# A change to a kernel

A Trainium2 kernel in raw Bass. Each change is traced through the code before it is run; then its result is given, and at the end why.

## The inputs

From the reference program:

~~~python
D_MODEL = 1024
BATCH = 1
SEQ = 1024
DEPTH = 1
N_MIXERS = 2
EPS = 1e-6
GDN_QK_HEADS = 8
GDN_V_HEADS = 16
GDN_HEAD_DIM = 128
GDN_CONV = 4
GDN_CHUNK = 64
GDN_QK_W = GDN_QK_HEADS * GDN_HEAD_DIM
GDN_V_W = GDN_V_HEADS * GDN_HEAD_DIM
GDN_CONV_W = 2 * GDN_QK_W + GDN_V_W
GDN_IN = GDN_CONV_W + GDN_V_W + 2 * GDN_V_HEADS
NSA_HEADS = 16
NSA_GROUPS = 4
NSA_HPG = NSA_HEADS // NSA_GROUPS
NSA_HEAD_DIM = 64
NSA_CMP_LEN = 32
NSA_CMP_STRIDE = 16
NSA_SLC_LEN = 64
NSA_TOP_K = 8
NSA_WINDOW = 512
NSA_QBLOCK = 128
NSA_Q_W = NSA_HEADS * NSA_HEAD_DIM
NSA_KV_W = NSA_GROUPS * NSA_HEAD_DIM
NSA_IN = 2 * NSA_Q_W + 6 * NSA_KV_W + 3 * NSA_HEADS
REL_BUCKETS = 32
REL_MAX_DIST = 128
NEG_INF = -1e30
N_HEADS_A = 4
HEAD_DIM_A = 64
W_A = N_HEADS_A * 2 * HEAD_DIM_A
N_HEADS_B = 4
HEAD_DIM_B = D_MODEL // 8
W_B = N_HEADS_B * HEAD_DIM_B
CONV_W = 4
Q_BLOCK = 128
MLSTM_CHUNK = 64
N_IN = 4 * W_A + 5 * W_B + 2 * N_HEADS_B + 2 * D_MODEL
_drawn_inputs = setup_inputs
def setup_inputs(seed=0):
    out = dict(first_inputs(seed))
    for name, value in second_inputs(seed + 1).items():
        if name != "x":
            out[name + "_2"] = value
    return out
def setup_inputs(seed=0):
    import zlib
    import numpy as np
    out = dict(_drawn_inputs(seed))
    spreads = {}
    factors = {'ada_b': 3.06}
    for name, (base, spread) in spreads.items():
        noise = np.random.default_rng([zlib.crc32(name.encode()), seed]).standard_normal(out[name].shape)
        drawn = base * np.exp(spread * noise) if base else spread * noise
        out[name] = jnp.asarray(drawn.astype(out[name].dtype))
    for name, factor in factors.items():
        out[name] = (out[name] * factor).astype(out[name].dtype)
    return out
~~~

## The kernel

This version passes the check below. Parts that the changes do not touch are left out, as marked.

~~~python
from contextlib import ExitStack
import numpy as np
import concourse.bass as bass
from concourse import mybir
F32 = mybir.dt.float32
F32R = mybir.dt.float32r
ALU = mybir.AluOpType
ACT = mybir.ActivationFunctionType
AX = mybir.AxisListType.X
P = 128
D = 1024
T = 1024
KD = D // P
# ... lines 14 to 16 left out
QK_HEADS = 8
V_HEADS = 16
DH = 128
# ... lines 20 to 24 left out
HB = 4
TAPS = 4
NEG = -1.0e30
EXP_LN = "natural_log_exp_and_others"
def bc(ap, axis, n):
    ap = ap.unsqueeze(axis)
    shape = list(ap.shape)
    shape[axis] = n
    return ap.broadcast_to(shape)
def stage_norm(nc, ctx, io, keep):
    own = ExitStack()
    with own:
# ... lines 37 to 40 left out
        sem = nc.alloc_semaphore
# ... lines 42 to 99 left out
        def scalar(act):
            act.wait_ge(small_in, 48)
            nc.scalar.activation(cond[:], c_col[:], ACT.Silu).then_inc(cond_done, 1)
# ... lines 103 to 110 left out
            for i in range(2):
                nc.scalar.activation(rinv[:, i * HALF:(i + 1) * HALF], ps_ss[i][:], ACT.Ln,
                                     scale=1.0 / D, bias=keep["eps"][:, 0:1]).then_inc(ln_done, 1)
            act.wait_ge(ln_done, 2)
            nc.scalar.activation(rinv[:], rinv[:], ACT.Exp, scale=-0.5).then_inc(rinv_done, 1)
            for k in range(KD):
# ... lines 117 to 120 left out
                nc.scalar.activation(h[:, k % 3, :], x_sb[:, k, :], ACT.Identity,
                                     scale=gain[:, k:k + 1], bias=mod[:, k:k + 1]).then_inc(h_done, 1)
                act.wait_ge(h_done, k + 1)
                nc.scalar.activation(h_hi[:, k, :], h[:, k % 3, :], ACT.Copy).then_inc(hi_done, 1)
# ... lines 125 to 149 left out
        def vector(dve, split):
            def add_up(ring, landed, total, done, k):
                dve.wait_ge(landed[k % RING], 16 * (k // RING + 1))
                if k == 0:
                    nc.vector.tensor_scalar(total[:], ring[:, 0, :], cond[:, 0:1], None, ALU.mult).then_inc(done, 1)
                else:
                    dve.wait_ge(done, k)
                    nc.vector.scalar_tensor_tensor(total[:], ring[:, k % RING, :], cond[:, k:k + 1],
                                                   total[:], ALU.mult, ALU.add).then_inc(done, 1)
            def normed(k):
                nc.vector.tensor_tensor(x_sb[:, k, :], x_sb[:, k, :], rinv[:], ALU.mult).then_inc(xn_done, 1)
            def modulate(blocks, bank, part):
# ... lines 162 to 164 left out
                scale = mod[:, KD + blocks.start:KD + blocks.stop]
# ... lines 166 to 168 left out
                nc.vector.tensor_scalar_add(gain[:, blocks], scale, 1.0).then_inc(mod_done, 1)
# ... lines 170 to 184 left out
            modulate(slice(0, FIRST), ps_first, 0)
# ... lines 186 to 188 left out
            modulate(slice(FIRST, KD), ps_mod, 1)
# ... lines 190 to 197 left out
        def vector_gate(dve):
            dve.wait_ge(mod_ready, 3)
            nc.vector.tensor_tensor(keep["gate"][:], ps_gate[:, 0:KD], ada_b[:, 2 * KD:3 * KD], ALU.add
# ... lines 201 to 212 stand in the diff
        j, h = s[1:3]
# ... lines 214 to 227 stand in the diff
                behind.append((scale, ("norm",) + w))
    def send(n):
        nonlocal sent, behind
        for _ in range(min(n, len(slices) - sent)):
            s = slices[sent]
            if s[2:] == (0, 1):
                out.append(("split", s[1]))
            elif s[2:] == (0, 2):
                out.append(("weights", s[1]))
            out.append(s)
            sent += 1
            behind = [(n - 1, x) for n, x in behind]
            out.extend(x for n, x in sorted(behind, key=lambda e: e[0]) if n <= 0)
            behind = [(n, x) for n, x in behind if n > 0]
            if s[3] == KD - 1:
                finish(s)
    g = i - 1
    if i == 0:
        send(2 * 2 * KD)
        out.extend([("gcols",), ("bcast", 0), ("edge", 0)])
        for b in range(4):
            for what in ("decay", "dexp"):
                out.append((what, 0, b))
                send(4)
        send(len(slices))
        return out + [x for n, x in sorted(behind, key=lambda e: e[0])]
    if i == 1:
        out.append(("reset", 0))
        send(2)
        out.append(("queries", 0))
        for b in range(4):
            out.extend([("gram", 0, b), ("grammul", 0, b)])
            send(2)
        for b in range(4):
            out.extend([("vcols", 0, b), ("kcols", 0, b), ("vmul", 0, b), ("kmul", 0, b)])
            send(1)
    ahead = i < QK_HEADS
    out.append(("lanes_in",))
    send(AHEAD - sent)
    for q in range(LANE_STEPS):
        out.append(("lane", q))
        send(5)
# ... lines 270 to 276 stand in the diff
        out.append(("merge", q))
        send(4)
    if ahead:
        out.append(("dexp", i, 0))
# ... lines 281 to 298 left out
    send(len(slices))
    return out + [x for n, x in sorted(behind, key=lambda e: e[0])]
def stage_deltanet(nc, ctx, io, keep, norm):
    own = ExitStack()
    with own:
# ... lines 304 to 307 left out
        sem = nc.alloc_semaphore
        h_hi, h_lo, ident, ones = keep["h_hi"], keep["h_lo"], keep["ident"], keep["ones"]
        w_raw, w_hi, w_lo, tri, conv_w, adt = (keep[n] for n in ("w_raw", "w_hi", "w_lo", "tri", "conv_w", "adt"))
        pre = sb("pre", [P, 2, TAPS - 1 + T])
# ... lines 312 to 332 left out
        eg = sb("eg", [P, NT, V_HEADS])
        nbe = sb("nbe", [P, NT, V_HEADS])
# ... lines 335 to 338 left out
        p_mone, p_mtwo, p_turn, p_pre = ps("p_mone"), ps("p_mtwo"), ps("p_turn"), ps("p_pre")
        p_head = [ps("p_head0"), ps("p_head1")]
        p_query = [p_mone, p_mtwo]
        grow = vb[:].rearrange("p a b c -> p (a b c)")[:, 0:T]
# ... lines 343 to 349 stand in the diff
        half_done = sem("b_half"); evac_done = sem("b_evac"); conv_step = sem("b_conv")
        pad_set = sem("b_pad"); silu_done = sem("b_silu")
        nsq_done = sem("b_nsq"); nss_done = sem("b_nss"); nln = sem("b_nln"); nexp = sem("b_nexp"); nmul = sem("b_nmul")
        z_stored = sem("b_zst")
        g_act = sem("b_gact"); g_dve = sem("b_gdve"); g_pe = sem("b_gpe"); g_out = sem("b_gout")
        rows_in = sem("b_rows")
        diff_done = sem("b_diff"); mask_done = sem("b_mask"); decay_done = sem("b_decay"); dbeta_done = sem("b_dbeta")
        edge_dve = sem("b_edged"); edge_act = sem("b_edgea"); gl_done = sem("b_gl"); qexp = sem("b_qexp"); qd_done = sem("b_qd")
        gram_ready = sem("b_gram"); gram_used = sem("b_gramu")
        v_ready = sem("b_vr"); vb_done = sem("b_vb"); k_ready = sem("b_kr"); kd_done = sem("b_kd")
        relayed = sem("b_relay"); al_in = sem("b_alin"); eye_in = sem("b_eyein"); lane_done = sem("b_lane")
# ... lines 361 to 366 left out
        N_DIAG = 16 * (2 * NB - 1)
        N_ACT, N_DVE = 5, 4
        Uu = U[:].rearrange("p c a t -> p (c a) t")
# ... lines 370 to 376 stand in the diff
            return (NT * i + c) % SLOTS
        def gams(i, b):
            return gam[:, slot(i, 2 * b):slot(i, 2 * b) + 2]
        def job_bank(J, h):
# ... lines 381 to 388 stand in the diff
            return bank[lo:hi, 0:(n1 - n0) * w].rearrange("p (u t) -> p u t", t=w)
        with nc.Block() as block:
            @block.sync
            def _(sp):
# ... lines 393 to 404 left out
                for i in range(N_IT):
                    g = i - 1
                    for s in plans[i]:
                        if s[0] == "weights" and 2 < job(i, s[1]) + 2 < N_JOBS:
                            load(job(i, s[1]) + 2)
                        elif s[0] == "bcast":
                            if i == 0:
                                sp.wait_ge(g_dve, 11)
                                sp.wait_ge(g_act, 5)
                                sp.dma_start(io["grows"][0:V_HEADS, :], grow[0:V_HEADS, :]).then_inc(g_out, 16)
                                sp.dma_start(io["grows"][V_HEADS:2 * V_HEADS, :], grow[32:48, :]).then_inc(g_out, 16)
# ... lines 416 to 421 left out
                            for kind in range(2):
                                for a in range(2):
                                    r = kind * V_HEADS + 2 * i + a
                                    sp.dma_start(rows[:, kind, a, :], io["grows"][r:r + 1, :].broadcast_to([P, T])
                                                 ).then_inc(rows_in, 16)
                        elif s[0] == "grammul":
# ... lines 428 to 431 left out
                            for n in range(NB):
                                first = n * 2 * NT + 4 * b
                                sp.dma_start(io["a_lanes"][first:first + 4].rearrange("u s t -> s u t"),
# ... lines 435 to 457 left out
                                    "u t s -> t u s")).then_inc(diag_in, 16)
                            for n in range(NB):
                                sp.dma_start(Uu[blk(n), :, blk(n)], io["u_lanes"][n * 2 * NT:(n + 1) * 2 * NT].rearrange(
                                    "u s t -> s u t")).then_inc(diag_in, 16)
# ... lines 462 to 468 stand in the diff
                            sp.dma_start(io["o_scr"][2 * g:2 * g + 2, :, c * P:(c + 1) * P].rearrange("a p t -> p a t"),
                                         oT[:, c % 2]).then_inc(o_stored[c % 2], 16)
                sp.wait_ge(z_stored, 16 * V_HEADS)
                for q in range(2):
                    sp.wait_ge(o_stored[q], 16 * QK_HEADS * NT // 2)
            @block.gpsimd
            def _(pool):
                pool.wait_ge(norm["gate_set"], 7)
                nc.gpsimd.memset(U[:], 0.0).then_inc(u_zero, 1)
                nc.gpsimd.memset(TD[:], 0.0).then_inc(u_zero, 1)
                pool.wait_ge(cst, 48)
                for i in range(N_IT):
# ... lines 481 to 506 left out
            def _(act):
                def evac(J, h, func=ACT.Copy):
                    act.wait_ge(half_done, 2 * J + h + 1)
                    nc.scalar.activation(pre[:, J % 2, TAPS - 1 + h * HALF:TAPS - 1 + (h + 1) * HALF], job_bank(J, h)[:],
                                         func).then_inc(evac_done, 1)
                norm["scalar"](act)
                def first_tap(i, j):
                    nc.scalar.activation(conv_dst(i, j), pre[:, job(i, j) % 2, 0:T], ACT.Copy,
                                         scale=conv_w[:, i, j, 0:1]).then_inc(conv_step, 1)
# ... lines 516 to 519 left out
                evac(0, 0)
                evac(0, 1)
                act.wait_ge(evac_done, 2)
                nc.scalar.activation(gt0[0:48, :], pre[0:48, 0, TAPS - 1:], ACT.Identity, scale=adt[0:48, 2:3],
                                     bias=adt[0:48, 1:2]).then_inc(g_act, 1)
                evac(1, 0)
                evac(1, 1)
                act.wait_ge(evac_done, 4)
# ... lines 528 to 533 left out
                nc.scalar.activation(grow[0:16, :], gt0[0:16, :], ACT.Exp, scale=-1.0).then_inc(g_act, 1)
                for i in range(N_IT):
                    g = i - 1
                    for s in plans[i]:
                        if s[0] == "evac":
                            j, h = s[1:]
                            J = job(i, j)
                            if J == 1:
                                continue
                            if h == 0:
                                if J == 2:
# ... lines 545 to 555 stand in the diff
                                                 ).then_inc(g_act, 1)
                            act.wait_ge(g_act, 6)
                            nc.scalar.activation(eg[:], cols[:, :, 32:48], ACT.Exp).then_inc(g_act, 1)
                        elif s[0] == "tap" and s[2] == 0 and i + s[1]:
                            j = s[1]
                            act.wait_ge(evac_done, 2 * job(i, j) + 2)
# ... lines 562 to 570 left out
                        elif s[0] == "silu":
                            j = s[1]
                            act.wait_ge(conv_step, 16 * i + 4 * (j + 1))
                            nc.scalar.activation(conv_dst(i, j), conv_dst(i, j), ACT.Silu).then_inc(silu_done, 1)
# ... lines 575 to 584 left out
                        elif s[0] == "norm":
# ... lines 586 to 594 left out
                            nc.scalar.activation(nrm[m % 2], nrm[m % 2], ACT.Exp, scale=-0.5,
# ... lines 596 to 617 left out
                        elif s[0] == "merge":
                            q = s[1]
                            act.wait_ge(merge_ready, 4 * g + q + 1)
                            if q == 0:
                                act.wait_ge(nmul, 4 * min(i + 1, QK_HEADS))
                                nc.scalar.activation(PM[32:64, :, 0:BLK], grid(p_mone, 32, 64, BLK, 0, 16),
                                                     ACT.Copy).then_inc(merge_act, 1)
                            elif q == 1:
                                nc.scalar.activation(TD[32:64, :, 0:BLK], grid(p_turn, 32, 64, BLK, 0, 16),
                                                     ACT.Copy, scale=-1.0).then_inc(merge_act, 1)
                                nc.scalar.activation(Uu[0:32, :, 32:64], grid(p_turn, 0, 32, BLK, 0, 16),
                                                     ACT.Copy, scale=-1.0).then_inc(merge_act, 1)
                            elif q == 2:
                                nc.scalar.activation(PM[64:128, 0:8, :], grid(p_mone, 64, 128, 2 * BLK, 0, 8),
                                                     ACT.Copy).then_inc(merge_act, 1)
                            else:
                                nc.scalar.activation(Uu[0:64, 0:8, 64:128], grid(p_turn, 0, 64, 2 * BLK, 0, 8),
                                                     ACT.Copy, scale=-1.0).then_inc(merge_act, 1)
                        elif s[0] == "solve":
# ... lines 637 to 639 left out
                            for a in range(2):
                                act.wait_ge(solve_ready, 2 * m + a + 1)
                                nc.scalar.activation(vn[:, a, :], p_head[a][:, P:2 * P], ACT.Copy).then_inc(vn_done, 1)
                        elif s[0] == "write":
# ... lines 644 to 648 left out
                            nc.scalar.activation(oT[:, c % 2].rearrange("p a c -> p (a c)"), p_query[c % 2][:, 0:256],
                                                 ACT.Copy).then_inc(o_done, 1)
            @block.tensor
            def _(pe):
                def piece(J, h, k):
                    if h == 0 and k == 0:
                        pe.wait_ge(w_lo_done, J + 1)
                    if k == 0 and J >= 2:
# ... lines 657 to 664 stand in the diff
                    last = nc.tensor.matmul(bank, lo, h_hi[:, k, cut], start=False, stop=(k == KD - 1))
                    if k == KD - 1:
                        last.then_inc(half_done, 1)
# ... lines 668 to 672 left out
                for i in range(N_IT):
                    g = i - 1
                    for s in plans[i]:
                        if s[0] == "slice":
                            if job(i, s[1]) > 1:
                                piece(job(i, s[1]), s[2], s[3])
# ... lines 679 to 695 left out
                        elif s[0] == "gram":
# ... lines 697 to 700 left out
                            for t in range(2):
                                c = slice((2 * b + t) * P, (2 * b + t + 1) * P)
# ... lines 703 to 721 left out
                            last.then_inc(v_ready, 1)
                        elif s[0] == "kcols":
                            p, b = s[1:]
                            pe.wait_ge(nmul, 4 * (p + 1))
# ... lines 726 to 732 stand in the diff
                            last.then_inc(k_ready, 1)
                        elif s[0] == "merge":
                            q = s[1]
                            pe.wait_ge(merge_act, N_ACT * g + (0, 1, 2, 4)[q])
                            pe.wait_ge(merge_dve, N_DVE * g + q)
                            if q == 0:
# ... lines 739 to 742 left out
                                else:
                                    pe.wait_ge(kd_done, 4)
                                for u in range(2 * NT):
                                    for r, bank in enumerate((p_mone, p_mtwo)):
# ... lines 747 to 784 left out
                        elif s[0] == "write":
# ... lines 786 to 788 left out
                            pe.wait_ge(kd_done, 4 * (g + 1))
# ... lines 790 to 800 left out
            def _(dve):
# ... lines 802 to 810 left out
                for q in range(2):
                    nc.vector.memset(pre[:, q, 0:TAPS - 1], 0.0).then_inc(pad_set, 1)
# ... lines 813 to 819 left out
                def tap(i, j, q):
                    dst = conv_dst(i, j)
                    dve.wait_ge(conv_step, 16 * i + 4 * j + q)
                    nc.vector.scalar_tensor_tensor(dst, pre[:, job(i, j) % 2, q:q + T], conv_w[:, i, j, q:q + 1], dst,
# ... lines 824 to 828 left out
                for q in range(1, TAPS):
# ... lines 830 to 838 left out
                for t in range(NT):
                    c = slice(t * P, (t + 1) * P)
                    nc.vector.tensor_tensor_scan(grow[32:48, c], ones[32:48, :], gt1[32:48, c], 0.0,
                                                 ALU.mult, ALU.add).then_inc(g_dve, 1)
                for i in range(N_IT):
                    g = i - 1
                    for s in plans[i]:
                        if s[0] == "split" and 2 < job(i, s[1]) + 1 < N_JOBS:
                            split(job(i, s[1]) + 1)
# ... lines 848 to 873 left out
                        elif s[0] == "edge":
                            p = s[1]
                            dve.wait_ge(rows_in, 64 * (p + 1))
                            if p >= 1:
                                dve.wait_ge(kd_done, 4 * p)
# ... lines 879 to 909 left out
                        elif s[0] == "kmul":
# ... lines 911 to 915 left out
                            nc.vector.tensor_tensor(
                                kd[:, 2 * b:2 * b + 2],
                                bc(k_bank(p)[:, 0:256].rearrange("p (t c) -> p t c", t=2), 2, 2),
                                bc(edl[:, 2 * b:2 * b + 2, :], 3, P), ALU.mult).then_inc(kd_done, 1)
# ... lines 920 to 938 left out
                        elif s[0] == "merge":
                            q = s[1]
                            dve.wait_ge(merge_ready, 4 * g + q + 1)
                            if q == 0:
                                dve.wait_ge(nmul, 4 * min(i + 1, QK_HEADS))
# ... lines 944 to 984 left out
def stage_out(nc, io, keep, own):
    if True:
        def sb(name, shape, dt=F32):
            return own.enter_context(nc.sbuf_tensor(name, shape, dt))
        sem = nc.alloc_semaphore
        h_hi, h_lo, ones, eps, ident = (keep[n] for n in ("h_hi", "h_lo", "ones", "eps", "ident"))
        y2_hi = sb("y2_hi", [P, V_HEADS - KD - 2, T], F32R)
        y2_lo = sb("y2_lo", [P, V_HEADS - KD - 2, T], F32R)
# ... lines 993 to 1012 left out
        total = ob[:, 1:3, :]
# ... lines 1014 to 1026 left out
        steps = [(q, n) for q in range(len(CH_PASS)) for n in range(V_HEADS)]
        first_ch = [sum(CH_PASS[:q]) for q in range(len(CH_PASS))]
        def sync(sp, next_load):
# ... lines 1030 to 1038 left out
            for m in range(len(steps)):
                if m < V_HEADS:
# ... lines 1041 to 1043 left out
                    sp.dma_start(zb[:, m % 3, :], io["z_scr"][m]).then_inc(oz_in[m % 3], 16)
# ... lines 1045 to 1057 left out
        def scalar(act):
            def squares(k):
                act.wait_ge(both_set, 5)
                act.wait_ge(bank_used, 2 * (k + 1))
                for r in range(2):
                    if 2 <= k < KD - 1:
                        act.wait_ge(added, 2 * (k - 2) + r + 1)
                    elif k < 2:
                        act.wait_ge(ylo_done, V_HEADS)
                        act.wait_ge(ss_done, V_HEADS)
                    dst = total[:, r, :] if k == 0 else zb[:, r, :] if k == KD - 1 else sq[:, r, :]
                    nc.scalar.activation(dst, x1[:, k, :], ACT.Square,
                                         scale=(1.0 if r else both[:, k:k + 1])).then_inc(sq2, 1)
            nc.scalar.preload_act_table_set(EXP_LN)
            def square(n):
# ... lines 1073 to 1079 left out
            nc.scalar.activation(both[:], both[:], ACT.Exp, scale=0.5).then_inc(both_set, 1)
            square(0)
            for n in range(V_HEADS):
# ... lines 1083 to 1085 left out
                for i in range(2):
                    nc.scalar.activation(rinv[:, i * HALF:(i + 1) * HALF], p_ss[i][:], ACT.Ln,
                                         scale=1.0 / DH, bias=eps[:, 0:1]).then_inc(ln_done, 1)
                act.wait_ge(ln_done, 2 * n + 2)
                nc.scalar.activation(rinv[:], rinv[:], ACT.Exp, scale=-0.5).then_inc(rinv_done, 1)
                if n + 1 < V_HEADS:
                    square(n + 1)
                act.wait_ge(y_done, n + 1)
                nc.scalar.activation(y(0, n), zb[:, n % 3, :], ACT.Copy).then_inc(yhi_done, 1)
# ... lines 1095 to 1097 left out
            for i in range(2):
                nc.scalar.activation(rin2[:, i * HALF:(i + 1) * HALF], p_s2[i][:], ACT.Ln, scale=1.0 / D,
                                     bias=eps2[:, 0:1]).then_inc(ln2, 1)
            act.wait_ge(ln2, 2)
            nc.scalar.activation(rin2, rin2, ACT.Exp, scale=-0.5).then_inc(ri2, 1)
            for k in range(KD):
                act.wait_ge(hh, k + 1)
                nc.scalar.activation(h_hi[:, k, :], hn[k % 3], ACT.Copy).then_inc(hhi, 1)
                if k == 1:
                    act.wait_ge(y_done, V_HEADS)
                    act.wait_ge(ss2, 2)
                    for i in range(2):
                        nc.scalar.activation(rinv[:, i * HALF:(i + 1) * HALF], p_ss[i][:], ACT.Ln, scale=1.0 / D,
                                             bias=eps[:, 0:1]).then_inc(ln2, 1)
                if k == 2:
                    act.wait_ge(ln2, 4)
                    nc.scalar.activation(rinv[:], rinv[:], ACT.Exp, scale=-0.5).then_inc(ri2, 1)
            act.wait_ge(rt_ready, 1)
            for i in range(2):
                nc.scalar.activation(keep["rin_col"][:, 4 * i:4 * i + 4], p_ss[i][:, 0::P], ACT.Copy
# ... lines 1118 to 1120 left out
        def tensor(pe, next_pieces):
# ... lines 1122 to 1131 left out
            def final_sums(r, part):
                bank = (p_s2, p_ss)[r]
                src = (total, sq, zb)[part]
                if part == 0:
                    pe.wait_ge(added, 2 * (KD - 3) - 1 + r)
                    pe.wait_ge(ln_done, 2 * V_HEADS)
# ... lines 1138 to 1145 left out
            for m, (q, n) in enumerate(steps):
# ... lines 1147 to 1179 left out
        def vector(dve, next_split):
            def drain(q):
                dve.wait_ge(w_used, V_HEADS * (q + 1))
# ... lines 1183 to 1240 left out
            dve.wait_ge(w_used, 2 * V_HEADS + KD + 2)
# ... lines 1242 to 1269 left out
MIX_JOBS = mix_jobs()
MIX_LIST = [("if", 0)] + [job for jobs in MIX_JOBS for job in jobs]
MIX_AT = {job: J for J, job in enumerate(MIX_LIST)}
SCORES = [(t, a) for t in range(NT) for a in range(t // 4 + 1)]
def mix_plan(i):
    recurs = i > 0
    slices = [("slice", MIX_AT[job], h, k) for job in MIX_JOBS[i] for h in range(2) for k in range(KD)]
# ... lines 1277 to 1300 left out
    total = sum(weight(s) for s in steps)
    out, sent, passed = [], 0, 0
    def send(upto):
        nonlocal sent, behind
        while sent < min(upto, len(slices)):
            s = slices[sent]
            if s[2:] == (0, 2):
                out.append(("weights", s[1]))
            out.append(s)
            sent += 1
            behind = [(n - 1, x) for n, x in behind]
            out.extend(x for n, x in behind if n <= 0)
            behind = [(n, x) for n, x in behind if n > 0]
            if s[3] == KD - 1:
                out.append(("evac", s[1], s[2]))
                if s[2] == 1:
                    name = MIX_LIST[s[1]][0]
                    if name in ("qb", "kb"):
                        j = ("qb", "kb").index(name)
                        behind += [(1 + 2 * q, ("tap", j, q)) for q in range(TAPS)] + [(10, ("silu", j))]
                    if name in MIX_GATES:
                        out.append(("gstore", s[1]))
# ... lines 1323 to 1332 left out
def stage_mix(nc, io, keep, own):
    if True:
# ... lines 1335 to 1338 left out
        sem = nc.alloc_semaphore
# ... lines 1340 to 1342 left out
        pre = sb("m_pre", [P, TAPS - 1 + T])
# ... lines 1344 to 1388 left out
        N_IT = HB + 1
        plans = [mix_plan(i) for i in range(N_IT)]
        order = [ordinals(p) for p in plans]
        N_JOBS = len(MIX_LIST)
# ... lines 1393 to 1396 left out
        half_done = sem("d_half"); evac_done = sem("d_evac"); conv_step = sem("d_conv"); silu_done = sem("d_silu")
# ... lines 1398 to 1410 left out
        def job(i, j):
            return MIX_AT[(MIX_INPUTS[j], i)]
        def job_bank(J, h):
            return p_sc[:, h * HALF:(h + 1) * HALF] if J == 1 else p_job[h][:]
        def load(sp, J):
            if J >= 1:
                sp.wait_ge(w_lo_done, J)
            sp.dma_start(w_raw[:], io["w2"][J] if J < N_JOBS else io["w3"][0]).then_inc(w_in, 16)
# ... lines 1419 to 1426 left out
        def piece(pe, J, h, k):
            if h == 0 and k == 0:
                pe.wait_ge(w_lo_done, J + 1)
            if k == 0 and J >= 2:
                pe.wait_ge(evac_done, 2 * (J - 1) + h + 1 if J > 2 else h + 1)
# ... lines 1432 to 1439 left out
        def sync(sp, next_load):
# ... lines 1441 to 1445 left out
            sp.wait_ge(evac_done, 2)
            sp.dma_start(r_i[0:4, :], pre[32:36, TAPS - 1:]).then_inc(i_moved, 16)
            for i in range(N_IT):
# ... lines 1449 to 1452 left out
                for s in plans[i]:
# ... lines 1454 to 1472 left out
                    elif s[0] == "gstore":
                        name, head = MIX_LIST[s[1]]
                        sp.wait_ge(evac_done, 2 * s[1] + 2)
# ... lines 1476 to 1492 left out
        def scalar(act):
            def evac(J, h, out, func=ACT.Copy, scale=1.0):
                act.wait_ge(half_done, 2 * J + h + 1)
                nc.scalar.activation(out[:, h * HALF:(h + 1) * HALF], job_bank(J, h), func,
                                     scale=scale).then_inc(evac_done, 1)
# ... lines 1498 to 1506 left out
            for i in range(N_IT):
                g = i - 1
                o, n = order[i]
                for s in plans[i]:
# ... lines 1511 to 1538 left out
                    elif s[0] == "gcols":
                        act.wait_ge(g_pe, 1)
                        nc.scalar.activation(cols[:, 0], p_t[0][:, 0:32].rearrange("p (t h) -> p t h", h=HB),
                                             ACT.Copy).then_inc(g_act, 1)
                        nc.scalar.activation(cols[:, 1], p_t[0][:, 32:64].rearrange("p (t h) -> p t h", h=HB),
                                             ACT.Exp, scale=-1.0).then_inc(g_act, 1)
                    elif s[0] == "silu":
                        dst = (qb, kb)[s[1]][:, i % 2, :]
                        act.wait_ge(conv_step, 8 * i + 4 * (s[1] + 1))
                        nc.scalar.activation(dst, dst, ACT.Silu).then_inc(silu_done, 1)
# ... lines 1549 to 1575 left out
                    elif s[0] == "blend":
# ... lines 1577 to 1580 left out
                        nc.scalar.activation(sc[:, t % 2, 1, 0:w], sc[:, t % 2, 1, 0:w], ACT.Copy,
                                             scale=r1[:, t % 2:t % 2 + 1]).then_inc(p1_done, 1)
                    elif s[0] == "cols":
# ... lines 1584 to 1589 left out
                        if w == 0:
                            if g >= 1:
                                act.wait_ge(app_ready, NT * g)
                            nc.scalar.activation(va[:, cut, :], src, ACT.Copy).then_inc(cols_done, 1)
                        elif w == 1:
# ... lines 1595 to 1597 left out
                            nc.scalar.activation(v1[:, cut, 0:P], src, ACT.Copy).then_inc(cols_done, 1)
                        else:
                            act.wait_ge(edge_act, 2 * g + 1)
                            for t in range(4):
                                last = nc.scalar.activation(kw[:, 4 * h + t, :], bank[:, t * P:(t + 1) * P], ACT.Copy,
                                                            scale=wk[:, 4 * h + t:4 * h + t + 1])
                            last.then_inc(cols_done, 1)
                    elif s[0] == "turn":
# ... lines 1606 to 1611 left out
                        nc.scalar.activation(PT[:, 4 * q:4 * q + nb, :].rearrange("p b c -> p (b c)"),
                                             p_t[o[s] % 2][:, 0:nb * P], ACT.Copy).then_inc(turn_cp, 1)
                    elif s[0] == "update":
# ... lines 1615 to 1619 left out
                        nc.scalar.activation(hb[:], p_u[:, 0:P], ACT.Copy, scale=den[:, 1:2]).then_inc(hb_done, 1)
                    elif s[0] == "out":
# ... lines 1622 to 1628 left out
                        nc.scalar.activation(hT[:, c * P:(c + 1) * P], p_u[:, 256:256 + P],
                                             ACT.Copy).then_inc(out_cp, 1)
        def tensor(pe):
            for i in range(N_IT):
                g = i - 1
                o, n = order[i]
                for s in plans[i]:
# ... lines 1636 to 1646 left out
                    elif s[0] == "cols":
                        w, h = s[1:]
                        m = 6 * g + o[s]
                        pe.wait_ge(evac_done, 2 * job(g, 5) + 2)
# ... lines 1651 to 1662 left out
                    elif s[0] == "score":
                        t, a = s[1:]
                        m = NSC * g + 2 * o[s]
                        pe.wait_ge(evac_done, 2 * job(g, 1) + 2)
# ... lines 1667 to 1724 left out
        def vector(dve):
            nc.vector.memset(pre[:, 0:TAPS - 1], 0.0).then_inc(set_up, 1)
# ... lines 1727 to 1735 left out
            dve.wait_ge(evac_done, 2)
# ... lines 1737 to 1767 left out
            for i in range(N_IT):
                g = i - 1
                o, n = order[i]
                for s in plans[i]:
                    if s[0] == "weights" and 2 < s[1] + 1:
                        split(dve, s[1] + 1)
                    elif s[0] == "tap":
# ... lines 1775 to 1777 left out
                        if q == 0:
                            dve.wait_ge(evac_done, 2 * job(i, 3 + j) + 2)
# ... lines 1780 to 1881 left out
MERGE_JOBS = ([("ga", c) for c in range(KD)] + [("gb", 0)]
              + [job for c in range(1, KD) for job in (("gb", c), ("ab", c - 1))] + [("ab", KD - 1)])
def stage_merge(nc, io, keep, own, mix):
    if True:
# ... lines 1886 to 1889 left out
        sem = nc.alloc_semaphore
# ... lines 1891 to 1918 left out
        at = {job: J for J, job in enumerate(MERGE_JOBS)}
# ... lines 1920 to 1925 left out
        def load(sp, J):
            if J >= 3:
                sp.wait_ge(w_lo_done, J - 2)
            elif J == 2:
                sp.wait_ge(mix["low_made"], mix["jobs"] + 1)
# ... lines 1931 to 1973 left out
        def scalar(act):
            def square(n):
# ... lines 1976 to 1988 left out
            def merged_hi(k):
                act.wait_ge(m3, k + 1)
                nc.scalar.activation(h_hi[:, k, :], mg[:, k, :], ACT.Copy).then_inc(mg_hi, 1)
            def wo_part(k):
                act.wait_ge(wo_in[k], 16)
                nc.scalar.activation(y_hi[:, k, :], wo_raw[k], ACT.Copy).then_inc(wo_hi, 1)
            square(0)
            for n in range(NY):
# ... lines 1997 to 2000 left out
                for i in range(2):
                    nc.scalar.activation(rinv[:, i * HALF:(i + 1) * HALF], p_ss[i][:], ACT.Ln, scale=1.0 / P,
                                         bias=eps[:, 0:1]).then_inc(ln_done, 1)
                act.wait_ge(ln_done, 2 * n + 2)
                nc.scalar.activation(rinv[:], rinv[:], ACT.Exp, scale=-0.5).then_inc(ri_done, 1)
                if n + 1 < NY:
                    square(n + 1)
# ... lines 2008 to 2028 left out
            for t in range(NT):
# ... lines 2030 to 2039 left out
                nc.scalar.activation(rr[:, 0:1], rr[:, 0:1], ACT.Ln, scale=1.0 / D, bias=eps[:, 0:1]).then_inc(r_ln, 1)
                act.wait_ge(r_ln, 2 * t + 1)
                nc.scalar.activation(rr[:, 0:1], rr[:, 0:1], ACT.Exp, scale=-0.5).then_inc(r_ln, 1)
        def tensor(pe):
# ... lines 2044 to 2051 left out
            def three(bank, J, k, hi_rhs, lo_rhs, first, final):
                hi, lo = w_hi[:, 1 - J % 2, k * P:(k + 1) * P], w_lo[:, 1 - J % 2, k * P:(k + 1) * P]
                nc.tensor.matmul(bank, hi, hi_rhs, start=first, stop=False)
                nc.tensor.matmul(bank, hi, lo_rhs, start=False, stop=False)
                return nc.tensor.matmul(bank, lo, hi_rhs, start=False, stop=final)
            for J, (what, c) in enumerate(MERGE_JOBS):
                if J:
                    pe.wait_ge(w_lo_done, J)
                else:
                    pe.wait_ge(mix["low_made"], mix["jobs"] + 1)
                    pe.wait_ge(mix["evacuated"], 2 * mix["jobs"])
                if what == "ab":
# ... lines 2064 to 2068 left out
                    for q in range(2):
                        for i in range(2):
                            cut = slice(i * HALF, (i + 1) * HALF)
# ... lines 2072 to 2077 left out
                else:
# ... lines 2079 to 2081 left out
                    for i in range(2):
                        cut = slice(i * HALF, (i + 1) * HALF)
# ... lines 2084 to 2099 left out
            for t in range(NT):
                cut = slice(t * P, (t + 1) * P)
# ... lines 2102 to 2105 left out
                for k in range(KD):
# ... lines 2107 to 2109 left out
                    for i in range(2):
                        c = slice(i * HALF, (i + 1) * HALF)
# ... lines 2112 to 2121 left out
        def vector(dve):
            def split(J):
# ... lines 2124 to 2126 left out
                else:
                    dve.wait_ge(mix["jobs_done"], 2 * mix["jobs"])
# ... lines 2129 to 2167 left out
            for J in range(KD, NJ):
# ... lines 2169 to 2174 left out
                if what == "ab":
# ... lines 2176 to 2181 left out
                    for i in range(2):
                        cut = slice(i * HALF, (i + 1) * HALF)
                        last = nc.vector.tensor_tensor(mg[:, c, cut], banks[4 + i][:], mg[:, c, cut], ALU.mult)
                    last.then_inc(m1, 1)
                    for i in range(2):
                        cut = slice(i * HALF, (i + 1) * HALF)
# ... lines 2188 to 2197 left out
            for t in range(NT):
# ... lines 2199 to 2201 left out
                for i in range(2):
                    c = slice(i * HALF, (i + 1) * HALF)
# ... lines 2204 to 2212 left out
                for i in range(2):
                    c = slice(i * HALF, (i + 1) * HALF)
# ... lines 2215 to 2220 left out
def stage_after(nc, ctx, io, keep):
    first, second, third = ExitStack(), ExitStack(), ExitStack()
    with ExitStack() as front:
        for name, shape, dt in (("m_raw", [P, KD * P], F32), ("m_hi", [P, 2, KD * P], F32R),
                                ("m_lo", [P, 2, KD * P], F32R)):
            keep[name] = front.enter_context(nc.sbuf_tensor(name, shape, dt))
        with first:
            out = stage_out(nc, io, keep, first)
# ... lines 2229 to 2260 left out
def _tiles(w, starts, width=P):
    k = w.shape[0] // P
    out = []
    for cols in starts:
        pieces, at = [], 0
        for place, first, n in cols:
            if place > at:
                pieces.append(np.zeros((w.shape[0], place - at), w.dtype))
            pieces.append(w[:, first:first + n])
# ... lines 2270 to 2289 left out
def _layout(inputs):
    a = {k: np.asarray(v) for k, v in inputs.items()}
    qk, vw = QK_HEADS * DH, V_HEADS * DH
    first = [[(0, 2 * qk + 2 * vw, 16), (32, 2 * qk + 2 * vw + 16, 16)]]
    conv = []
    for g in range(QK_HEADS + 1):
        if g < QK_HEADS:
# ... lines 2297 to 2304 stand in the diff
    at2 = {"qa": 0, "ka": wa, "va": 2 * wa, "za": 3 * wa, "qb": 4 * wa, "kb": 4 * wa + wb, "vb": 4 * wa + 2 * wb,
           "ob": 4 * wa + 3 * wb, "zb": 4 * wa + 4 * wb}
    second = [[(0, gates2 + HB, HB), (32, gates2, HB)]]
# ... lines 2308 to 2314 left out
    m = {
# ... lines 2316 to 2320 left out
        "w1": _tiles(a["gdn_w_in"][0], first),
# ... lines 2322 to 2341 left out
def build(nc, io):
    with ExitStack() as ctx:
# ... lines 2344 to 2352 left out
        with nc.cleanup_on_exit(), ExitStack() as front:
            for name, shape, dt in (("w_raw", [P, KD * P], F32), ("w_hi", [P, 2, KD * P], F32R),
                                    ("w_lo", [P, 2, KD * P], F32R), ("tri", [P, P], F32),
                                    ("conv_w", [P, QK_HEADS, 4, TAPS], F32), ("adt", [P, 3], F32)):
                keep[name] = front.enter_context(nc.sbuf_tensor(name, shape, dt))
            stage_deltanet(nc, ctx, io, keep, stage_norm(nc, ctx, io, keep))
        stage_after(nc, ctx, io, keep)
SCRATCH = {
    "grows": (2 * V_HEADS, T),
# ... lines 2362 to 2364 left out
    "z_scr": (V_HEADS, P, T),
    "o_scr": (V_HEADS, P, T),
# ... lines 2367 to 2376 left out
    io = {}
    for name, a in arrays.items():
        io[name] = nc.dram_tensor("in_" + name, a.shape, F32, kind="ExternalInput").ap()
    for name, shape in SCRATCH.items():
        io[name] = nc.dram_tensor(name, shape, F32, kind="Internal").ap()
# ... lines 2382 to 2385 left out
~~~

## The check

Each version is built for the chip and then run in the instruction-level simulator with its race detector on. The run must end, and the outputs must be finite and agree with the reference within bounds. A version can fail by a data race, a semaphore race, a deadlock, NaN or inf, wrong values, a read of memory that it has not written, or a refusal by the build. The simulator fills memory that was never written with NaN and refuses most reads of bytes that still belong to an earlier tile.

## Change 1, to the kernel above

~~~diff
--- before.py
+++ after.py
@@ -201,12 +201,19 @@
                                     ).then_inc(mod_done, 1)
     return {"sync": sync, "scalar": scalar, "tensor": tensor, "vector": vector, "vector_gate": vector_gate, "tensor_gate": tensor_gate,
             "gate_set": mod_done, "gates_added": gacc_done}
-JOBS = 6
+N_CONV = [4] * QK_HEADS + [0]
+Z_SHARE = (0, 2, 2, 1, 2, 1, 2, 1, 5)
+CARRIED = (3, 5, 7)
+JOB_AT = [1 + sum(N_CONV[:i]) + sum(Z_SHARE[:i]) for i in range(QK_HEADS + 2)]
 SLOTS = NT + 2
 AHEAD = 10
 def plan(i):
-    jobs = (list(range(4)) if i < QK_HEADS else []) + (list(range(4, JOBS)) if i else [])
-    slices = [("slice", j, h, k) for j in jobs for h in range(2) for k in range(KD)]
+    halves = [(j, h) for j in range(N_CONV[i] + Z_SHARE[i]) for h in range(2)]
+    if i in CARRIED:
+        halves = [(-1, 1)] + halves
+    if i + 1 in CARRIED:
+        halves.pop()
+    slices = [("slice", j, h, k) for j, h in halves for k in range(KD)]
     out, behind = [], []
     sent = 0
     def finish(s):
@@ -214,14 +221,14 @@
         out.append(("evac", j, h))
         if h == 0:
             return
-        if j < 4:
+        if 0 <= j < N_CONV[i]:
             for q in range(TAPS):
                 behind.append((1 + q, ("tap", j, q)))
             behind.append((15, ("silu", j)))
-        if j >= 4:
+        else:
             out.append(("zstore", j))
-        if j == 1:
-            for m, (square, total, scale) in enumerate(((1, 5, 6), (7, 11, 14), (20, 30, 31), (32, 36, 38))):
+        if j == 1 and N_CONV[i]:
+            for m, (square, total, scale) in enumerate(((1, 5, 6), (7, 11, 14), (17, 22, 23), (24, 28, 30))):
                 w = (m // 2, m % 2)
                 behind.append((square, ("nsquare",) + w))
                 behind.append((total, ("nsum",) + w))
@@ -270,7 +277,7 @@
         if ahead and q == 2:
             out.append(("bcast", i))
     out.extend([("lanes_out",), ("diag_in",)])
-    send(80 - sent)
+    send(len(slices) - 16 - sent)
     if ahead:
         out.append(("decay", i, 0))
     for q in range(4):
@@ -343,7 +350,7 @@
         gt0 = vb[:].rearrange("p a b c -> p (a b c)")[:, T:2 * T]
         gt1 = kd[:].rearrange("p a b c -> p (a b c)")[:, 0:T]
         N_IT = QK_HEADS + 1
-        N_JOBS = 1 + JOBS * QK_HEADS
+        N_JOBS = JOB_AT[-1]
         plans = [plan(i) for i in range(N_IT)]
         cst = sem("b_cst")
         w_in = sem("b_w_in"); w_hi_done = sem("b_w_hi"); w_lo_done = sem("b_w_lo")
@@ -370,7 +377,7 @@
         atu = at[:].rearrange("p c a t -> p (c a) t")
         TL = AL
         def job(i, j):
-            return JOBS * i - 1 + j - (4 if i == QK_HEADS else 0) if i else 1 + j
+            return JOB_AT[i] + j
         def conv_dst(i, j):
             return (qv[:, 0, :], kT[:, i % 2, :], qv[:, 1, :], qv[:, 2, :])[j]
         def slot(i, c):
@@ -381,8 +388,13 @@
             return (p_mone, p_mtwo)[h] if J == 1 else p_job[h]
         def k_bank(p):
             return p_job[1] if p else p_mone
+        def z_head(i, j):
+            return job(i, j) - 1 - sum(N_CONV[:i + (j >= 0)])
+        def first_right(J):
+            return [i for i in range(2, N_IT) if J == JOB_AT[i] - (i in CARRIED)]
         def before(J):
-            return ((J + 1) // JOBS, (J + 1) % JOBS) if J > JOBS - 2 else (0, J - 1)
+            i = max(i for i in range(N_IT) if JOB_AT[i] <= J)
+            return i, J - JOB_AT[i]
         def blk(n):
             return slice(n * BLK, (n + 1) * BLK)
         def grid(bank, lo, hi, w, n0, n1):
@@ -462,7 +474,7 @@
                         elif s[0] == "zstore":
                             J = job(i, s[1])
                             sp.wait_ge(evac_done, 2 * J + 2)
-                            sp.dma_start(io["z_scr"][2 * g + s[1] - 4], pre[:, J % 2, TAPS - 1:]).then_inc(z_stored, 16)
+                            sp.dma_start(io["z_scr"][z_head(i, s[1])], pre[:, J % 2, TAPS - 1:]).then_inc(z_stored, 16)
                         elif s[0] == "write":
                             g, c = i - 1, s[1]
                             sp.wait_ge(o_done, NT * g + c + 1)
@@ -545,11 +557,11 @@
                                     act.wait_ge(g_act, 2)
                                 elif J > 2:
                                     it, jt = before(J - 2)
-                                    if jt < 4:
+                                    if jt < N_CONV[it]:
                                         act.wait_ge(conv_step, 16 * it + 4 * (jt + 1))
                                     else:
-                                        act.wait_ge(z_stored, 16 * (2 * (it - 1) + jt - 3))
-                            evac(J, h, ACT.Silu if j >= 4 else ACT.Copy)
+                                        act.wait_ge(z_stored, 16 * (z_head(it, jt) + 1))
+                            evac(J, h, ACT.Copy if 0 <= j < N_CONV[i] else ACT.Silu)
                         elif s[0] == "gcols":
                             act.wait_ge(g_pe, 1)
                             nc.scalar.activation(cols[:].rearrange("p a b -> p (a b)"), p_turn[:], ACT.Copy
@@ -657,8 +669,8 @@
                         pe.wait_ge(evac_done, 2 * (J - 1) + h + 1 if J > 2 else h + 1)
                     cut = slice(h * HALF, (h + 1) * HALF)
                     hi, lo = w_hi[:, J % 2, k * P:(k + 1) * P], w_lo[:, J % 2, k * P:(k + 1) * P]
-                    if h == 1 and k == 0 and J > JOBS and J % JOBS == JOBS - 1:
-                        pe.wait_ge(kd_done, 4 * (J // JOBS + 1))
+                    if h == 1 and k == 0 and first_right(J):
+                        pe.wait_ge(kd_done, 4 * first_right(J)[0])
                     bank = job_bank(J, h)[:]
                     nc.tensor.matmul(bank, hi, h_hi[:, k, cut], start=(k == 0), stop=False)
                     nc.tensor.matmul(bank, hi, h_lo[:, k, cut], start=False, stop=False)
@@ -726,7 +738,7 @@
                             if b >= 1:
                                 pe.wait_ge(kd_done, 4 * p + b)
                             elif p >= 1:
-                                pe.wait_ge(evac_done, 2 * job(p, JOBS - 1) + 2)
+                                pe.wait_ge(evac_done, 2 * JOB_AT[p + 1] - (p + 1 in CARRIED))
                             for t in range(2):
                                 last = nc.tensor.transpose(k_bank(p)[:, t * P:(t + 1) * P],
                                                            kT[:, p % 2, (2 * b + t) * P:(2 * b + t + 1) * P], ident[:])
@@ -2297,8 +2309,7 @@
             own = [g * P, qk + g * P, 2 * qk + 2 * g * P, 2 * qk + (2 * g + 1) * P]
             conv.append(own)
             first += [[(0, c, P)] for c in own]
-        if g:
-            first += [[(0, 2 * qk + vw + (2 * (g - 1) + q) * P, P)] for q in range(2)]
+        first += [[(0, 2 * qk + vw + (sum(Z_SHARE[:g]) + q) * P, P)] for q in range(Z_SHARE[g])]
     cw = a["gdn_conv_w"][0]
     wa, wb = HA * 2 * DA, HB * DH
     gates2 = 4 * wa + 5 * wb
~~~

### Trace

1. Hunks in order.
 - Plan: `JOBS` becomes `N_CONV`, `Z_SHARE`, `CARRIED`, `JOB_AT`; the half list gains `(-1, 1)` or loses its last entry.
 - `finish`: the conv/z test, and the norm offsets of m=2 and m=3.
 - `send(80 - sent)` becomes `send(len(slices) - 16 - sent)`.
 - `N_JOBS`, `job`; new `z_head`, `first_right`; new `before`.
 - SP `zstore` index into `z_scr`.
 - ACT `evac`: wait on `conv_step` or `z_stored`, and the function.
 - PE `piece`: `kd_done` wait before `p_job[1]`. PE `kcols`: `evac_done` wait.
 - `_layout`: weight tile order.

2. Job numbers. `Z_SHARE` sums to 16. `JOB_AT` = 1, 5, 11, 17, 22, 28, 33, 39, 44, 49. `N_JOBS` is 49, and the old 1+6*8 is also 49. `job(0,0)`=1 and `job(8,4)`=48.

3. Halves. Plan 1 has 12 halves (96 slices). Plans 2, 4 and 6 have 12-1=11. Plans 3, 5 and 7 have 10+1=11 (88 slices). Plan 8 has 10 (80). Plan 2 ends with job 16 h=0, and plan 3 starts with `job(3,-1)`=16, h=1. Each half is therefore sent once in the old global order, so the counters `2*J+h+1` of `half_done` and `evac_done` still name the right half. "split" and "weights" hang on h=0 slices only, so a carried half repeats neither.

4. Do weights and heads agree? `_layout` gives group g its four conv tiles, then z tiles at `sum(Z_SHARE[:g]) + q`. Group 2: jobs 15, 16 take heads 2, 3. `z_head(2,4)`=15-1-12=2. For the carried job, `z_head(3,-1)`=16-1-`sum(N_CONV[:3])`=15-12=3. Group 7: job 43 gives 43-1-32=10. Group 8: jobs 44..48 give 11..15. All sixteen match the offsets. The old `if g` guard is not needed, since `Z_SHARE[0]` is 0.

5. Function and store of the carried half. `finish` with j=-1, h=1 takes the else branch and emits `("zstore", -1)`. `evac` picks `ACT.Silu` since `0 <= j` fails. In plan 8 `N_CONV` is 0, so j=0..4 are all Silu and stored, and `j == 1 and N_CONV[i]` emits no norms. SP waits `evac_done >= 2*16+2` = 34 before storing `pre[:, 0]`, which covers both halves.

6. Reuse of `pre`. Evac (18,0) writes slot 0, last used by job 16. `before(16)`: greatest i with `JOB_AT[i] <= 16` is 2, giving (2,5), so it waits `z_stored >= 16*4`=64. That store comes after slice 8 of plan 3, and evac (18,0) after slice 8+16+8=32, so the producer stands earlier. Evac (22,0) waits for job 20=(3,3): `conv_step >= 64`; those taps come at slices 73..76 of plan 3. Last: evac (48,0), `before(46)`=(8,2), head 13, `z_stored >= 224`.

7. Can `z_stored` be met by the wrong increments? The Trainium skill (DMA page) warns that two DMAs sharing one semaphore can fill each other's count. Store J+1 may be in flight when evac J+2 waits for store J. The old waits, `16 * (2*(it-1)+jt-3)`, met the same situation: job 9's store was awaited with job 10's already issued. The run of five in plan 8 does not deepen it, because evac J+2 itself gates store J+2. At most two are outstanding, as before. The change adds no new depth, though the shared count stays a residual risk.

8. `p_job[1]` as `k_bank`. `kcols` p waits for `2*JOB_AT[p+1] - (p+1 in CARRIED)`. For p=1: 22 = evac (10,1). For p=2: 34-1=33 = evac (16,0), which already implies (15,1), the last right half sent. For p=7: 88 = evac (43,1). In plan 2 no half sent after (15,1) uses `p_job[1]` until the carried half.

9. The other direction: the first right half of plan i must wait for kmul of p=i-1. `first_right` matches J = 11, 16, 22, 27, 33, 38, 44 for i=2..8, waiting `kd_done` 8, 12, ..., 32. Old: J=11 gave 4*(1+1)=8, in agreement. The h==1 test on job 16 now falls at plan 3's first slice rather than its ninth. Could that precede kmul of p=2? Plan 3 opens with `lanes_in` and `send(10)` and no kmul between, and the old wait at slice 8 needed the same kmuls earlier, so they stand in the hidden tail of plan 2. No cycle appears.

10. Norms against merge. ACT and DVE merge q=0 wait `nmul >= 4*min(i+1, 8)`. Every norm of plan i must therefore stand before merge 0, or those engines block themselves. Job 1's right half ends at slice 32, or at 8+32=40 in a carried plan. The last norm comes at +30: 70. Merge 0 comes after `len(slices) - 16` = 72 slices, so 70 precedes it. The old offset 38 would have given 78; the shortened offsets are what keep this in order. In plan 1, 62 against 80.

11. Are the shortened offsets early for their inputs? Silu of j=1 is at +15, nsquare (1,0) at +17, nsum +22, norm +23. Then nsquare (1,1) +24, nsum +28, norm +30. The order square, sum, scale, next square holds. In plan 0 `send(32)` then eight `send(4)` give +32, so all norms come out among the decay items. The scratch behind nsquare is in left-out lines.

12. Late conv in carried plans. Job j=3 ends at slice 72, its taps at 73..76, its silu at 87, now among the merges. The plan sends 88 slices by the end of merge 3's `send(4)`, so the silu precedes `dexp` and the hidden vcols. The printed merge waits (`merge_ready`, `merge_act`, `merge_dve`, `nmul`, `kd_done`) name no silu or conv counter. The taps write `qv[:, 2, :]`, while the printed merge writes go to `PM`, `TD`, `Uu`. No conflict shows; DVE's merge body is left out.

13. Weight buffers. `w_hi[:, J % 2]` is filled by split(J+1) at slice (J,0,1). For J=17 that comes after (16,1,7) on PE, in the same global order as before. The split body is left out but counts jobs.

14. Plan 8 grows to 80 slices; `send(64 - sent)` leaves 16 for the merges, and a negative argument sends nothing. Final `z_stored >= 256` matches sixteen stores.

15. Weighing: job numbering, head mapping, bank guards and plan order all agree over first, carried and last trips. The riskiest new access is the carried right half writing `p_job[1]` at the start of plans 3, 5, 7, closed by `pe.wait_ge(kd_done, 4 * first_right(J)[0])`. The tightest order is norm at 70 before merge at 72. The forecast is a pass; the residue lies in left-out merge and norm lines.

Verdict before the run: it passes the check (chance of passing: 85 in 100).

### Result

The version failed with a semaphore race.

~~~text
SemaphoreRace: SP (I-705) increments semaphore 146:b_zst from 192 to 208 and is not ordered after Activation (I-2376)'s wait for it >= 192, which can be met by SP (I-701) (incremented it to 192) and also by this update: on hardware the wait may pass after either.
~~~

## Trying a fix

Step 7 names this shared-count hazard but discounts it. The Activation wait for 192 belongs to evac (46,0), awaiting head 11; SP's 192-to-208 update is head 12, gated only by evac (45,1). Plan 8's five consecutive z jobs expose it. Alternating two counters puts evac J+2's wait before the next update.

~~~diff
--- before.py
+++ after.py
@@ -358,5 +358,5 @@
         pad_set = sem("b_pad"); silu_done = sem("b_silu")
         nsq_done = sem("b_nsq"); nss_done = sem("b_nss"); nln = sem("b_nln"); nexp = sem("b_nexp"); nmul = sem("b_nmul")
-        z_stored = sem("b_zst")
+        z_stored = [sem("b_zst0"), sem("b_zst1")]
         g_act = sem("b_gact"); g_dve = sem("b_gdve"); g_pe = sem("b_gpe"); g_out = sem("b_gout")
         rows_in = sem("b_rows")
@@ -475,5 +475,6 @@
                             J = job(i, s[1])
                             sp.wait_ge(evac_done, 2 * J + 2)
-                            sp.dma_start(io["z_scr"][z_head(i, s[1])], pre[:, J % 2, TAPS - 1:]).then_inc(z_stored, 16)
+                            zh = z_head(i, s[1])
+                            sp.dma_start(io["z_scr"][zh], pre[:, J % 2, TAPS - 1:]).then_inc(z_stored[zh % 2], 16)
                         elif s[0] == "write":
                             g, c = i - 1, s[1]
@@ -481,5 +482,6 @@
                             sp.dma_start(io["o_scr"][2 * g:2 * g + 2, :, c * P:(c + 1) * P].rearrange("a p t -> p a t"),
                                          oT[:, c % 2]).then_inc(o_stored[c % 2], 16)
-                sp.wait_ge(z_stored, 16 * V_HEADS)
+                for q in range(2):
+                    sp.wait_ge(z_stored[q], 16 * V_HEADS // 2)
                 for q in range(2):
                     sp.wait_ge(o_stored[q], 16 * QK_HEADS * NT // 2)
@@ -561,5 +563,6 @@
                                         act.wait_ge(conv_step, 16 * it + 4 * (jt + 1))
                                     else:
-                                        act.wait_ge(z_stored, 16 * (z_head(it, jt) + 1))
+                                        zh = z_head(it, jt)
+                                        act.wait_ge(z_stored[zh % 2], 16 * (zh // 2 + 1))
                             evac(J, h, ACT.Copy if 0 <= j < N_CONV[i] else ACT.Silu)
                         elif s[0] == "gcols":
~~~

Heads n and n+2 share a counter. Their jobs lie at least two apart, so the evac wait for head n precedes the evac that releases head n+2's store, carried halves included. Each counter ends at 128, which SP awaits. One more semaphore is allocated, and a left-out use of z_stored would break. A later fault hidden behind this one in plan 8 is possible; a pass is likelier. Chance of passing: 87 in 100.

The patched version passed the check.

The run confirms that one counter per head parity removes the reported race and that the two final waits, at 128 each, are met; the patched version was not run on a chip. The patch cures the fault. It keeps the `Z_SHARE` regrouping, adds no wait to ACT's path and costs one more semaphore. The four edits ran together, so none is proven alone.

## Why change 1 failed

The rule for a wait for at least a count: an increment that the wait did not count, but that could meet the wait in place of one that it counted, must be ordered after that wait or after the increments that it counted. The increment of store 45, to 208, is ordered after neither the wait for 192 in front of `evac(46, 0)` nor the increment of store 44. On a chip (not run), the Trainium skill's DMA page says two DMAs in flight can fill each other's count, so `evac(46, 0)` could overwrite `pre` slot 0 while store 44 still reads it. What ordered the old kernel's pairs is not settled by the printed lines.

The trace in hindsight. Step 7 held the fault and closed it wrongly. It dismissed the pair in flight with "The old waits... met the same situation" and "evac J+2 itself gates store J+2". The second remark is true but concerns the wrong store: the one able to meet the wait is J+1, and its gate, `evac_done >= 92`, is met by `evac(45, 1)`, which stands before the wait on ACT and does not depend on it.

The first remark took the old pass as protection without finding an ordering line. Old z jobs came two at a time at the end of a plan, and the wait on the first of a pair came in the following plan. In the new plan 8, store 45 and the wait on store 44 stand eight slices apart in one plan. That distance alone does not decide: in plan 3 store 16 and the wait for store 15 stand as close, and the message does not name them.

"At most two are outstanding" counts depth, but a shared count cannot tell the earlier of two stores in flight from the later. The patched version leaves that depth alone and separates the counts. Step 15 did not carry this risk into the ranking.

Step 13 also slips in an index: PE reads job J from `w_hi[:, J % 2]`, so `split(J + 1)` prepares the buffer of the other parity, `(J + 1) % 2`. This did not cause the failure. The job numbers, halves and head mapping in steps 2 to 4 recount correctly.

To carry over. When a change regroups DMA stores that share one completion semaphore, take each wait for store n and name the line that keeps the next store on that semaphore from meeting that wait in its place, for example by keeping it from being issued until that wait has passed or the stores it counts have landed; a bound of two in flight is not such a line.
